# A change to a kernel

A Trainium2 kernel in Tile. Each change is traced through the code before it is run; then its result is given, and at the end why.

## The inputs

From the reference program:

~~~python
D_MODEL = 2048
BATCH = 1
SEQ = 256
DEPTH = 1
GRID_W = 64
CTX_LEN = 256
HEAD_DIM = 128
N_HEADS = D_MODEL // HEAD_DIM
HEADS_A = N_HEADS // 2
HEADS_B = N_HEADS - HEADS_A
KV_A = 2
KV_B = 2
WINDOW = 128
BLOCK = 128
FFN_HIDDEN = -(-8 * D_MODEL // 768) * 256
ROPE_THETA = 10000.0
EPS = 1e-6
ATTN_SCALE = HEAD_DIM ** -0.5
DN_ALPHA = (2.0 * DEPTH) ** 0.25
DN_BETA = (8.0 * DEPTH) ** -0.25
QA_W = HEADS_A * HEAD_DIM
KA_W = KV_A * HEAD_DIM
QB_W = HEADS_B * HEAD_DIM
KB_W = KV_B * HEAD_DIM
IN_WIDTH = QA_W + 2 * KA_W + QB_W + 2 * KB_W
IN_SPLITS = [QA_W, QA_W + KA_W, QA_W + 2 * KA_W, QA_W + 2 * KA_W + QB_W, QA_W + 2 * KA_W + QB_W + KB_W]
MIX_WIDTH = QA_W + QB_W
kernel_name = 'hybrid_window_sink_global_qknorm_dit_layer'
_drawn_inputs = setup_inputs
def setup_inputs(seed: int = 0) -> dict:
    key = jax.random.key(seed)
    ks = jax.random.split(key, 20)
    f32 = jnp.float32
    nrm = lambda k, shape, s: jax.random.normal(k, shape, f32) * s
    D, F, L = D_MODEL, FFN_HIDDEN, DEPTH
    return {
        'x': nrm(ks[0], (BATCH, SEQ, D), 1.0),
        'c': nrm(ks[1], (BATCH, D), 1.0),
        'ctx': nrm(ks[2], (BATCH, CTX_LEN, D), 1.0),
        'c_ctx': nrm(ks[3], (D,), 1.0),
        'w_ada': nrm(ks[4], (L, D, 6 * D), 0.3 * D ** -0.5),
        'b_ada': nrm(ks[5], (L, 6 * D), 0.02),
        'w_in': nrm(ks[6], (L, D, IN_WIDTH), D ** -0.5),
        'q_norm_g': 1.0 + nrm(ks[7], (L, HEAD_DIM), 0.02),
        'k_norm_g': 1.0 + nrm(ks[8], (L, HEAD_DIM), 0.02),
        'sink_logit': nrm(ks[9], (L, HEADS_A), 0.5),
        'w_out': nrm(ks[10], (L, MIX_WIDTH, D), DN_BETA * MIX_WIDTH ** -0.5),
        'ln1_g': 1.0 + nrm(ks[11], (L, D), 0.02),
        'ln1_b': nrm(ks[12], (L, D), 0.02),
        'w_gate': nrm(ks[13], (L, D, F), D ** -0.5),
        'w_up': nrm(ks[14], (L, D, F), D ** -0.5),
        'w_down': nrm(ks[15], (L, F, D), DN_BETA * F ** -0.5),
        'ln2_g': 1.0 + nrm(ks[16], (L, D), 0.02),
        'ln2_b': nrm(ks[17], (L, D), 0.02),
    }
def setup_inputs(seed=0):
    import zlib
    import numpy as np
    out = dict(_drawn_inputs(seed))
    spreads = {}
    factors = {'ctx': 8.0,
     'c_ctx': 6.478,
     'b_ada': 7.828,
     'w_in': 3.805,
     'q_norm_g': 8.0,
     'k_norm_g': 8.0,
     'sink_logit': 8.0,
     'w_out': 3.706,
     'ln1_g': 7.826,
     'ln1_b': 8.156,
     'ln2_g': 8.492,
     'ln2_b': 8.223}
    for name, (base, spread) in spreads.items():
        noise = np.random.default_rng([zlib.crc32(name.encode()), seed]).standard_normal(out[name].shape)
        drawn = base * np.exp(spread * noise) if base else spread * noise
        out[name] = __import__('jax').numpy.asarray(drawn.astype(out[name].dtype))
    for name, factor in factors.items():
        out[name] = (out[name] * factor).astype(out[name].dtype)
    return out
~~~

## The kernel

This version passes the check below. Parts that the changes do not touch are left out, as marked.

~~~python
import heapq
import math
from contextlib import ExitStack
import numpy as np
import concourse.bass as bass
import concourse.tile as tile
from concourse import mybir
from concourse._compat import with_exitstack
from concourse.masks import make_identity
F32 = mybir.dt.float32
F32R = mybir.dt.float32r
BF16 = mybir.dt.bfloat16
# ... lines 13 to 18 left out
P = 128
D = 2048
KD = D // P
SEQ = 256
CTX = 256
NT = SEQ // P
FFN = 5632
KF = FFN // P
HD = 128
GRID_W = 64
EPS = 1e-6
SCALE = HD ** -0.5
ALPHA = 2.0 ** 0.25
NB = 512
G4 = 4
SUB = 2
NBLK = 6 * D // NB
GROUPS = ((0, 1), (1, 1), (2, 2), (4, 4), (8, 8))
BLOCKS = (2, 0, 5, 1, 3, 4)
RAW_BUFS = 4
HL_BUFS = 4
ADA_BUFS = 2
# ... lines 41 to 46 stand in the diff
ONE_F = 3
SPLIT_F = 10
# ... lines 49 to 54 stand in the diff
    def __init__(self, *pools):
        self.pools, self.pool, self.left = pools, None, 0
class Step:
    pass
class Flow:
    ENGINES = ("SP", "PE", "ACT", "DVE", "POOL")
    SAME = {"SP": 0, "PE": 0, "ACT": 60, "DVE": 80, "POOL": 80}
    OTHER = {"SP": 2000, "PE": 270, "ACT": 90, "DVE": 90, "POOL": 150}
# ... lines 63 to 69 stand in the diff
        s.after = [a if isinstance(a, tuple) else (a, 0) for a in after if a is not None]
        s.rank = (self.at if at is None else at, len(self.steps))
        for b in give:
            b.left += 1
        self.steps.append(s)
        return s
    def lag(self, a, b):
        return (self.SAME if a.eng == b.eng else self.OTHER)[a.eng]
    def forward(self):
        room, free, back, order, now = dict(self.room), dict(self.begin), [], [], 0.0
        later, ready = ({e: [] for e in self.ENGINES} for _ in range(2))
        left = {b: b.left for s in self.steps for b in s.give}
        for s in self.steps:
            s.next, s.left, s.when = [], len(s.after), 0.0
        for s in self.steps:
            for a, early in s.after:
                a.next.append((s, early))
            if not s.left:
                heapq.heappush(later[s.eng], (0.0, s.rank, s))
        while len(order) < len(self.steps):
            while back and back[0][0] <= now:
                room[heapq.heappop(back)[1]] += 1
            moved = False
            for e in self.ENGINES:
# ... lines 94 to 97 left out
                for item in sorted(ready[e]):
                    s = item[1]
                    pools = [next((p for p in b.pools if room[p] > 0), None) for b in s.take]
                    if None in pools or any(room[p] < pools.count(p) for p in pools):
# ... lines 102 to 104 left out
                    for b, p in zip(s.take, pools):
                        b.pool = p
                        room[p] -= 1
# ... lines 108 to 128 left out
        return order, max(s.start + s.ns for s in self.steps)
    def backward(self, end):
        free = {e: end for e in self.ENGINES}
        later, ready = ({e: [] for e in self.ENGINES} for _ in range(2))
        left, by, start, now = {s: len(s.next) for s in self.steps}, {s: end for s in self.steps}, {}, end
        for s in self.steps:
            if not left[s]:
                heapq.heappush(later[s.eng], (-end, -(s.start + s.ns), s.rank, s))
        while len(start) < len(self.steps):
# ... lines 138 to 152 left out
                times = [free[e] for e in self.ENGINES if free[e] < now and (ready[e] or later[e])]
                now = max(times + [-later[e][0][0] for e in self.ENGINES if later[e] and -later[e][0][0] < now])
        return start
    def run(self):
        best, end = None, math.inf
        for _ in range(self.ROUNDS):
            order, last = self.forward()
            if not order:
                break
            if last < end:
                best, end = [(s, s.start, [b.pool for b in s.take]) for s in order], last
            late = self.backward(last)
# ... lines 165 to 174 stand in the diff
              rope_cos, rope_sin, out):
    nc = tc.nc
    x, c, cx = x[0], c, cx[0]
    w_ada, w_in, w_out, w_gate, w_up, w_down = (w[0] for w in (w_ada, w_in, w_out, w_gate, w_up, w_down))
    main = ctx.enter_context(tc.tile_pool(name="main", bufs=1))
    wraw = ctx.enter_context(tc.tile_pool(name="wraw", bufs=RAW_BUFS))
    whl = ctx.enter_context(tc.tile_pool(name="whl", bufs=HL_BUFS))
    acc_ps = ctx.enter_context(tc.tile_pool(name="acc_ps", bufs=4, space=PSUM))
    wk_ps = ctx.enter_context(tc.tile_pool(name="wk_ps", bufs=4, space=PSUM))
    def acc_bank():
        return acc_ps.tile([P, NB], F32, tag="acc", name="acc")
    def wk_bank():
        return wk_ps.tile([P, NB], F32, tag="wk", name="wk")
    def run(steps):
        for s in steps:
# ... lines 190 to 195 left out
    ident = main.tile([P, P], F32, tag="ident", name="ident")
    make_identity(nc, ident)
    fill(main, 416)
    xt = main.tile([P, NT, D], F32, tag="xt", name="xt")
    stats = main.tile([P, NT, 4, 6], F32, tag="stats", name="stats")
    def raw_tile():
        return wraw.tile([P, G4 * NB], F32, tag="raw", name="raw")
    def load_raw(w, k0, nk, c0, width):
        raw = raw_tile()
        rv = raw[:, : nk * width]
        nc.sync.dma_start(
            rv.rearrange("p (k n) -> p k n", k=nk),
            w[k0 * P : (k0 + nk) * P, c0 : c0 + width].rearrange("(k p) n -> p k n", p=P),
        )
        return rv
    def load_split(w, k0, c0, nk=G4, width=NB, spare=False):
        return split_raw(load_raw(w, k0, nk, c0, width), spare)
    def split_raw(raw, spare=False):
        parts = []
        for s in range(0, raw.shape[-1], SUB * NB):
            n = min(SUB * NB, raw.shape[-1] - s)
            if spare:
                both = wraw.tile([P, 2, SUB * NB], F32R, tag="raw", name="hilo")
                hi, lo = both[:, 0, :], both[:, 1, :]
# ... lines 220 to 222 left out
            nc.scalar.copy(hi[:, :n], raw[:, s : s + n])
            nc.vector.tensor_tensor(lo[:, :n], raw[:, s : s + n], hi[:, :n].bitcast(F32), op=ALU.subtract)
            parts += [(hi[:, j : j + NB], lo[:, j : j + NB]) for j in range(0, n, NB)]
        return parts
    def split(hi, lo, src):
        nc.scalar.copy(hi, src)
        nc.vector.tensor_tensor(lo, src, hi.bitcast(F32), op=ALU.subtract)
    def mm3(ps, xh, xl, w, first, last, seeded=False):
        nc.tensor.matmul(ps, lhsT=xh, rhs=w[0], start=first, stop=False, skip_group_check=seeded)
        nc.tensor.matmul(ps, lhsT=xh, rhs=w[1], start=False, stop=False, skip_group_check=seeded)
        nc.tensor.matmul(ps, lhsT=xl, rhs=w[0], start=False, stop=last, skip_group_check=seeded)
    def rsqrt_steps(ss, n, done):
        st = {}
        def first():
            v = ss()
            st["y"] = pa.tile([P, n], F32, tag="rs_y", name="rs_y", bufs=5)
            st["t"] = pa.tile([P, n], F32, tag="rs_t", name="rs_t", bufs=5)
            nc.vector.tensor_scalar(v, v, 1.0 / HD, EPS, op0=ALU.mult, op1=ALU.add)
            nc.vector.tensor_single_scalar(st["t"].bitcast(I32), v.bitcast(I32), 1, op=ALU.logical_shift_right)
            nc.vector.tensor_scalar(st["y"].bitcast(I32), st["t"].bitcast(I32), -1.0, float(0x5F3759DF),
                                    op0=ALU.mult, op1=ALU.add)
        def newton(i):
            y, t = st["y"], st["t"]
            nc.gpsimd.tensor_mul(t, y, y)
            nc.gpsimd.tensor_mul(t, t, ss())
            nc.gpsimd.tensor_scalar(t, t, -0.5, 1.5, op0=ALU.mult, op1=ALU.add)
            nc.gpsimd.tensor_mul(y, y, t)
            if i == 2:
                done(y)
        return [first] + [lambda i=i: newton(i) for i in range(3)]
    scratch = ctx.enter_context(tc.tile_pool(name="scratch", bufs=1, space=bass.MemoryType.DRAM))
    ea = ExitStack()
    pa = ea.enter_context(tc.tile_pool(name="pa", bufs=1))
    araw = ea.enter_context(tc.tile_pool(name="araw", bufs=ADA_BUFS))
# ... lines 257 to 266 stand in the diff
    nc.vector.memset(cs[:, : KD * 4 + 32], 0.0)
    nc.scalar.activation(
        cs[:, : KD * 4].rearrange("p (k s) -> p s k", s=4)[:, 2:4, :],
        cps[:, : 2 * KD].rearrange("p (s k) -> p s k", s=2),
        AF.Silu,
    )
    sel = main.tile([P, 4], F32, tag="sel", name="sel")
    nc.vector.reduce_sum(sel, ident.rearrange("p (j s) -> p s j", j=4)[:, 0:4, :], axis=AX.X)
# ... lines 275 to 283 stand in the diff
        w = ns * width
        nk = G4 * NB // w
        def step(g):
            if g == 0:
                st["a"] = first_sums(sums(), starts, width)
            raw = raw_tile()
            vector_load(raw, starts, width, g)
            for i in range(G4 * NB // min(w, 2 * NB)):
                vector_sum(raw, st["a"], w, g, i)
            if g == KD // nk - 1:
                done(st["a"])
        return [lambda g=g: step(g) for g in range(KD // nk)]
    def first_sums(a, starts, width):
        nc.gpsimd.memset(a, 0.0)
        first_bias(a, starts, width)
        return a
    def first_bias(a, starts, width):
        for i, c0 in enumerate(starts):
            nc.sync.dma_start(a[0:1, i * width : (i + 1) * width], b_ada[0:1, c0 : c0 + width])
    def vector_load(raw, starts, width, g):
        ns = len(starts)
        nk = G4 * NB // (ns * width)
        rv = raw.rearrange("p (k i n) -> p i k n", k=nk, i=ns)
        for i, c0 in enumerate(starts):
            nc.sync.dma_start(
                rv[:, i],
                w_ada[g * nk * P : (g + 1) * nk * P, c0 : c0 + width].rearrange("(k p) n -> p k n", p=P),
            )
    def vector_sum(raw, a, w, g, i):
        piece = min(w, 2 * NB)
        f = i * piece
        j, c = f // w, f % w
        nc.vector.scalar_tensor_tensor(a[:, c : c + piece], raw[:, f : f + piece],
                                       cs[:, 4 * (g * (G4 * NB // w) + j) + 2, None], a[:, c : c + piece],
                                       op0=ALU.mult, op1=ALU.add)
    def vector_sums(width):
        return main.tile([P, 2 * NB], F32, tag="adav", name="adav")[:, :width]
    def rows_from(sb, dst, s):
        ps = wk_bank()
        nc.tensor.matmul(ps, lhsT=ones, rhs=sb[:, s : s + NB], start=True, stop=True)
        return lambda: nc.scalar.copy(dst[:, s : s + NB], ps)
    def ada_rows(c0, dst, sums):
        def done(sb):
# ... lines 327 to 329 left out
    shc = pa.tile([P, KD, 2], F32, tag="shc", name="shc")
    scc = pa.tile([P, KD, 2], F32, tag="scc", name="scc")
# ... lines 332 to 339 left out
    sinkb = pa.tile([P, 8], F32, tag="sinkb", name="sinkb")
    nsink = pa.tile([P, 8], F32, tag="nsink", name="nsink")
    identb = pa.tile([P, P], BF16, tag="identb", name="identb")
    maskb = pa.tile([P, 2, P], BF16, tag="maskb", name="maskb")
# ... lines 344 to 364 left out
    fill(pa, 448)
    F = Flow({"raw": RAW_BUFS, "araw": ADA_BUFS, "hl": HL_BUFS, "acc": 4, "wk": 4, "b4": NB4, "t2k": T2K},
             {"SP": 2100.0, "PE": 3800.0, "ACT": 4300.0, "DVE": 4000.0, "POOL": 4000.0})
    pools = {"raw": wraw, "araw": araw}
    qacc = [[pa.tile([P, NB], F32, tag=f"q{gi}{t}", name="qacc") for t in range(NT)] for gi in range(4)]
    def b4(shape, dtype, name):
        return pa.tile(shape, dtype, tag="b4", name=name, bufs=NB4)
    def t2k(name, shape=(P, NB), dtype=F32):
        return pa.tile(list(shape), dtype, tag="t2k", name=name, bufs=T2K)
    kvacc = [[b4([P, 2, NB], F32, "kvacc") for _ in range(2)] for _ in range(2)]
    kv_room = [[Buf("b4") for _ in range(2)] for _ in range(2)]
    F.room["b4"] -= 4
    for room in kv_room[0] + kv_room[1]:
# ... lines 378 to 394 stand in the diff
            hl = Buf("b4" if spare else "hl")
            hl.rooms = [hl, Buf("b4")] if spare else [hl]
            def cast(hl=hl, s=s, n=n):
                if spare:
                    hl.hi, hl.lo = (b4([P, SUB * NB], F32R, c) for c in ("hi", "lo"))
                else:
                    hl.hi = whl.tile([P, SUB * NB], F32R, tag="hi", name="hi")
                    hl.lo = whl.tile([P, SUB * NB], F32R, tag="lo", name="lo")
                nc.scalar.copy(hl.hi[:, :n], raw.t[:, s : s + n])
            def rest(hl=hl, s=s, n=n):
                nc.vector.tensor_tensor(hl.lo[:, :n], raw.t[:, s : s + n], hl.hi[:, :n].bitcast(F32), op=ALU.subtract)
            a = F.add("ACT", 60 + 0.87 * n, cast, [ld], hl.rooms)
            b = F.add("DVE", 60 + 1.06 * n, rest, [a], give=[raw])
            pieces.append((hl, (a, b)))
        return pieces
    def flow_seed(ps, src, after):
        def fn():
            ps.t, ps.seeded = acc_bank(), True
            nc.scalar.copy(ps.t, src())
        return F.add("ACT", 475, fn, after, [ps])
    def flow_products(hl, deps, ready, cols, ps, xs, first, last, prev):
        seed = first and prev is not None
        def fn():
            if first and not seed:
                ps.t, ps.seeded = acc_bank(), False
            for i, (c, x) in enumerate(zip(cols, xs)):
                xh, xl = x()
                mm3(ps.t, xh, xl, (hl.hi[:, c : c + NB], hl.lo[:, c : c + NB]),
# ... lines 423 to 431 stand in the diff
        def fn(g, i, raw, k0, k1):
            if g == i == k0 == 0:
                bank.t = wk_bank()
            for c in range(k0, k1):
                k = g * nk + c
                j = k % 4
                nc.tensor.matmul(
                    bank.t[32 * j : 32 * j + 32, :width], lhsT=cs[:, 4 * k + 2 - 2 * i : 4 * k + 34 - 2 * i],
                    rhs=raw.t[:, c * width : (c + 1) * width],
                    start=(i == 0 and k < 4), stop=(i == 1 and k >= KD - 4),
# ... lines 442 to 448 stand in the diff
                def both(g=g, r0=r0, r1=r1):
                    fn(g, 0, r0, 0, nk)
# ... lines 451 to 458 stand in the diff
            sb.t = t2k("ada")
            nc.scalar.copy(sb.t[:, :width], bank.t[:, :width])
        def sums():
            ps.t = wk_bank()
            for j in range(ncol):
                nc.tensor.matmul(ps.t[:, 4 * j : 4 * j + 4], lhsT=sb.t[:, j * P : (j + 1) * P], rhs=sel, start=True, stop=True)
        def add(i):
            pv = ps.t[:, 0 : 4 * ncol].rearrange("p (j i s) -> p j i s", i=2, s=2)
            bs, bc = (bcol[:, k : k + ncol, None].to_broadcast([P, ncol, 2]) for k in (c0 // P, c0 // P + KD))
            if i == 0:
                nc.vector.tensor_tensor(shift, pv[:, :, 0, :], bs, op=ALU.add)
            else:
# ... lines 471 to 477 stand in the diff
        parts = [(k, min(n, G4)) for k in range(k0, k0 + n, G4)]
        each = (span[1] - span[0]) / len(parts)
        for i, (k, m) in enumerate(parts):
            flow_part(k, m, span[0] + i * each, each)
    def flow_part(k0, n, at, each):
        ns = KD * n * P // (G4 * NB)
        ats = [at + each * 0.8 * (i + 0.5) / ns for i in range(ns)]
# ... lines 485 to 493 stand in the diff
        F.at = at + 0.5 * each if k0 else -2.0
        ns = dma_ns(n * P * SEQ * 4, n * P * 4)
        loads = [F.add("SP", max(ns, 500), load_x), F.add("SP", max(ns, 500), load_cx, take=[cx_room])]
        for s in range(2):
            F.at = at + (0.8 + 0.1 * s) * each
            rooms = [Buf("b4"), Buf("b4")]
            u[k0, s] = rooms, []
            for j0 in range(0, n, 2):
                nj = min(2, n - j0)
                ps, uf = Buf("wk"), Buf("t2k")
                def flip(s=s, j0=j0, nj=nj, ps=ps):
                    ps.t = wk_bank()
                    for j in range(nj):
                        for t in range(2):
# ... lines 508 to 520 stand in the diff
                    nc.scalar.copy(rooms[0].t[:, j0 : j0 + nj, :], uf.t[:, :nj, :])
                def rest(rooms=rooms, j0=j0, nj=nj, uf=uf):
                    nc.vector.tensor_tensor(rooms[1].t[:, j0 : j0 + nj, :], uf.t[:, :nj, :],
# ... lines 524 to 534 stand in the diff
        kvi = {2: 0, 5: 1}.get(b)
        gi = {0: 0, 1: 1, 3: 2, 4: 3}.get(b)
        rows = range(2 if kvi is None else 4)
        accs = [Buf("acc") for r in rows]
        sums = [qacc[gi][r] if kvi is None else kvacc[kvi][r // 2][:, r % 2, :] for r in rows]
        ends = {r: flow_seed(accs[r], lambda r=r: sums[r], [evacs[b, r], chunks[0][0][1][0]]) for r in rows} if g >= SEED_G else {}
        done = 0
        for (hl, deps), cols in chunks:
            kk = k0 + done
            base = kk - (kk - k0) % G4
            for r in rows:
                rooms, steps = u[base, r // 2]
                j0 = kk - base
                def operand(j, rooms=rooms, r=r):
                    tt = slice((r % 2) * P, (r % 2) * P + P)
                    return rooms[0].t[:, j, tt], rooms[1].t[:, j, tt]
# ... lines 551 to 556 stand in the diff
            done += len(cols)
        for r in rows:
            eng = "ACT" if g >= SEED_G or g == 0 and not (r % 2 or b < 2) else "DVE"
            def evac(dst=sums[r], ps=accs[r], eng=eng):
                if eng == "ACT":
                    nc.scalar.copy(dst, ps.t)
                elif g > 0:
                    nc.vector.tensor_add(dst, dst, ps.t)
                else:
                    nc.vector.tensor_copy(dst, ps.t)
            evacs[b, r] = F.add(eng, 520 if eng == "ACT" else 710 if g < 3 else 615, evac, [ends[r], evacs.get((b, r))], give=[accs[r]])
    def flow_blocks(g, bs, where=("raw", "araw")):
        k0, n = GROUPS[g]
# ... lines 570 to 576 stand in the diff
        for b in bs:
            chunks = []
            for c in range(0, n, G4):
                F.at = bs[b] + 0.01 * c
                for piece in flow_weights(w_in, k0 + c, min(n, G4), b * NB, NB, where):
                    chunks.append((piece, [0, NB]))
            flow_block(g, b, chunks)
    def head_rms(srcs, nh, after, scale=None):
        n = len(srcs) * nh
        st = {}
        def square(i, h):
            if i == h == 0:
                st["ss"] = pa.tile([P, n], F32, tag="ss", name="ss", bufs=6)
            sq = pa.tile([P, HD], BF16, tag="sq", name="sq", bufs=2)
            nc.scalar.activation(sq, srcs[i][:, h, :], AF.Square, accum_out=st["ss"][:, i * nh + h : i * nh + h + 1])
        def done(y):
            if scale is not None:
                f = pa.tile([P, n], F32, tag="qsc", name="qsc", bufs=4)
                nc.gpsimd.tensor_scalar_mul(f, y, scale)
# ... lines 596 to 598 left out
        for i in range(len(srcs)):
            for h in range(nh):
                squares.append(F.add("ACT", 300, lambda i=i, h=h: square(i, h), [*after, *squares[:1]]))
        prev = squares
        for i, f in enumerate(rsqrt_steps(lambda: st["ss"], n, done)):
            prev = [F.add("POOL" if i else "DVE", 1300 if i else 720, f, prev)]
        return squares, prev[0], lambda i: st["y"][:, i * nh : (i + 1) * nh]
# ... lines 606 to 618 left out
    def flow_keys(w):
# ... lines 620 to 622 left out
        rooms = [Buf("b4"), Buf("b4")]
        kT[w] = rooms, []
        root = scale = None
        if w:
            _, root, scale = head_rms([part(r) for r in range(4)], 2, ev)
# ... lines 628 to 664 left out
    def flow_queries(gi):
        rooms = [Buf("b4"), Buf("b4")]
# ... lines 667 to 669 left out
        if gi >= 2:
            sq, root, scale = head_rms([q.rearrange("p (h d) -> p h d", d=HD) for q in qacc[gi]], 4, ev, SCALE)
# ... lines 672 to 701 left out
    def flow_attend(gi, at, each):
# ... lines 703 to 705 left out
        root, scale = rms.get(gi, (None, None))
        for p in range(4):
# ... lines 708 to 732 left out
            def power(i, t=t, h0=h0, st=st, banks=banks, probs=probs):
                probs[i].t = t2k("pr")
                nc.scalar.activation(probs[i].t, banks[i].t, AF.Exp, bias=st["nm"][:, i : i + 1],
                                     scale=SCALE if gi < 2 else scale(t)[:, h0 + i : h0 + i + 1],
# ... lines 737 to 755 left out
            def get(pT=pT, st=st):
                pT.t = b4([P, 4, 2, P], F32, "pT")
                nc.sync.dma_start(pT.t.rearrange("p a h x -> p (a h x)"), st["hd"].rearrange("r i a x -> (r i) (a x)"))
            def values(pT=pT, o_ps=o_ps):
                o_ps.t = wk_bank()
                pv = pT.t.rearrange("p a h (k q) -> p k (a h) q", k=4)
                for k in range(4):
                    v = kvacc[w][k // 2][:, k % 2, (2 + kb) * HD : (3 + kb) * HD]
                    nc.tensor.matmul(o_ps.t[:, : 2 * P].rearrange("p (g q) -> p g q", q=32), lhsT=v, rhs=pv[:, k],
                                     start=k == 0, stop=k == 3)
# ... lines 766 to 806 left out
        ps = wk_bank()
# ... lines 808 to 817 left out
    def folded_columns(sb, n):
        if not grp:
            grp.append(pb.tile([P, 32], F32, tag="grp", name="grp"))
# ... lines 821 to 827 left out
        ps = wk_bank()
# ... lines 829 to 831 left out
    def second_modulation(g, sums):
        def done(sb):
# ... lines 834 to 839 left out
    def flow_vector(starts, width, a, span):
        w = len(starts) * width
        nk = G4 * NB // w
        F.at = span[0] - 20
        last = F.add("POOL", 2000, lambda: nc.gpsimd.memset(a, 0.0))
        last = F.add("SP", 500 * len(starts), lambda: first_bias(a, starts, width), [last, start])
        for g in range(KD // nk):
            F.at = span[0] + (span[1] - span[0]) * g / (KD // nk)
            room = Buf("araw")
            def load(g=g, room=room):
                room.t = araw.tile([P, G4 * NB], F32, tag="raw", name="raw")
                vector_load(room.t, starts, width, g)
            ld = F.add("SP", dma_ns(P * G4 * NB * 4, 2048), load, [start], take=[room])
            for i in range(G4 * NB // min(w, 2 * NB)):
                last = F.add("DVE", 1215, lambda g=g, i=i, room=room: vector_sum(room.t, a, w, g, i), [ld, last], give=[room])
        F.at = span[1]
# ... lines 856 to 886 left out
    def flow_out(gs, n, by_tile=False):
        accs = [Buf("acc") for _ in range(NT)]
        at, F.at = F.at, F.at - (AHEAD if by_tile else 0)
        pieces = [(gi, i, piece) for gi in gs for i, piece in enumerate(flow_weights(w_out, gi * 4, G4, n * NB, NB, W, by_tile))]
        F.at = at
        first = pieces[0][2][1][0]
        ends = {t: flow_seed(accs[t], lambda t=t: outacc[n, t], [outs[n, t], first]) for t in range(NT)} if gs[0] else {}
        def products(gi, i, piece, t):
            hl, deps = piece
            rooms, ready = oT[gi]
            def operand(j):
                return rooms[0].t[:, j, t * P : (t + 1) * P], rooms[1].t[:, j, t * P : (t + 1) * P]
            xs = [lambda j=2 * i + c: operand(j) for c in range(2)]
            ends[t] = s = flow_products(hl, deps, ready[t][2 * i : 2 * i + 2], [0, NB], accs[t], xs,
                                        (gi, i) == (gs[0], 0), (gi, i) == (gs[-1], 1), ends.get(t))
            for m in rooms:
                m.left += 1
                s.give.append(m)
        if by_tile:
            for t in range(NT):
                for p in pieces:
                    products(*p, t)
        else:
            for p in pieces:
                for t in range(NT):
                    products(*p, t)
        def finish(t):
            ps = accs[t]
            sl = slice(n * NB, (n + 1) * NB)
            def copy():
                if gs[0] == 0:
                    outacc[n, t] = pa.tile([P, NB], F32, tag=f"q{n}{t}", name="oacc")
                nc.scalar.copy(outacc[n, t], ps.t)
            def gate():
                nc.vector.tensor_mul(outacc[n, t], ps.t, g1b[:, sl])
            def base():
                nc.vector.scalar_tensor_tensor(xt[:, t, sl], xt[:, t, sl], ALPHA, outacc[n, t], op0=ALU.mult, op1=ALU.add)
            def spread():
                nc.vector.bn_stats(stats[:, t, n, :], xt[:, t, sl])
            if gs[-1] < 3:
                outs[n, t] = F.add("ACT", 475, copy, [ends[t], ropes[n, t]], give=[ps])
                return
            a = F.add("DVE", 710, gate, [ends[t], gates[n]], give=[ps])
            a = F.add("DVE", 710, base, [(a, 80)])
# ... lines 931 to 945 stand in the diff
    flow_inputs(0, (0.0, 0.0))
    T = 18.0
    last = len(GROUPS) - 1
    start = F.add("SP", 0, lambda: None, at=1e5)
    F.at = 150.0
    a = F.add("SP", 2500, const_loads, [start])
    tables = F.add("POOL", 6000, const_tables, [a])
    for g in range(last):
        n = GROUPS[g][1]
        dur = 10.9 * n + 4.0 * GROUPS[g + 1][1]
        if g == 0:
            bs = (8.0, 9.0)
        elif n == 1:
            bs = (T, T + dur)
        else:
            weight = [2, 1, 2, 1, 1, 1]
            bs = {b: T + dur * sum(weight[:i]) / 8 for i, b in enumerate(BLOCKS)}
# ... lines 963 to 966 left out
    start.after = [(last_load[0], 0)]
# ... lines 968 to 971 left out
    slot = 8.8
    for i, b in enumerate((1, 3, 4)):
        bs[b] = T + i * 2.3 * slot
    W = ("raw",)
    flow_blocks(last, {b: bs[b] for b in (2, 0, 5, 1, 3, 4)}, W)
    F.at = T - 20
    flow_keys(0)
    flow_queries(0)
    F.at = T - 4
    flow_attend(0, T, slot)
    F.at = T + 2.5 * slot
    flow_queries(1)
    F.at = T + 3 * slot
    flow_keys(1)
    flow_attend(1, T + 4 * slot, slot)
    F.at = T + 6.5 * slot
    flow_queries(2)
    flow_attend(2, T + 8 * slot, slot)
    F.at = T + 10 * slot
    flow_queries(3)
    flow_attend(3, T + 12 * slot, slot)
    TO = T + 6.8 * slot
# ... lines 994 to 996 left out
    F.at = T + 6 * slot
    def rows_of_gate(last_sum):
        res = []
        for n in range(4):
            st = {}
            def fn(n=n, st=st):
                st["copy"] = rows_from(g1b, g1b, n * NB)
            room = Buf("wk")
# ... lines 1005 to 1008 left out
    at = TO
    for (gs, n), ln in zip(first_outs, lens):
        F.at = at
# ... lines 1012 to 1014 left out
        F.at = END + 11 * n
        flow_out((2, 3), n, n == 3)
    F.at = T
# ... lines 1018 to 1027 left out
    ln_ready = F.add("DVE", 160, lambda: nc.vector.tensor_copy(lcol, lroom.t[:, : 2 * KD]), [a], give=[lroom])
# ... lines 1029 to 1038 left out
    bank1, prev = Buf("wk"), None
    for g in range(4):
        F.at = END + 25
        raw, ld = flow_load(w_ada, g * 4, 4, 3 * D + NB, NB)
        ld.after, ld.left = [(m0_sum, 2400)], 1
        F.at = END + 45
        def m1_sums(g=g, raw=raw):
            if g == 0:
                bank1.t = wk_bank()
            for j in range(4):
                nc.tensor.matmul(bank1.t[32 * j : 32 * j + 32, :], lhsT=cs[:, 4 * (g * 4 + j) + 2 : 4 * (g * 4 + j) + 34],
                                 rhs=raw.t[:, j * NB : (j + 1) * NB], start=g == 0, stop=g == 3)
        prev = F.add("PE", 900, m1_sums, [ld, prev], [bank1] if prev is None else [], [raw])
    st1 = {}
    def m1_copy():
        st1["sb"] = main.tile([P, 2 * NB], F32, tag="adav", name="adav1")[:, :NB]
        nc.scalar.copy(st1["sb"], bank1.t)
    def second_shifts(sb):
        ps = wk_bank()
# ... lines 1058 to 1060 left out
        bs = bcol[:, 3 * KD + 4 : 3 * KD + 8, None].to_broadcast([P, 4, 2])
        nc.vector.tensor_tensor(sh2[:, 4:8, :], pv[:, :, 0, :], bs, op=ALU.add)
    def second_scales(sb):
        ps = folded_columns(sb, 4)
        nc.vector.tensor_scalar_add(sc2[:, 4:8, 0], ps[:, :4], 1.0)
    def scalars(t):
        norm[t] = ln_scalars(t)
        normalise(0, t)
    def z_flip(t, kk):
        ps = wk_bank()
        for j in range(2):
            nc.tensor.transpose(ps[:, j * P : (j + 1) * P], xt[:, t, (kk + j) * P : (kk + j + 1) * P], ident)
        zbanks[t, kk] = ps
    zbanks = {}
    F.at = END + 50
    first_gate = flow_weights(w_gate, 0, G4, 0, NB, W)
# ... lines 1077 to 1082 stand in the diff
    F.run()
    ea.close()
    pb = ctx.enter_context(tc.tile_pool(name="pb", bufs=1, reuse_waits="tile"))
    u2h = pb.tile([P, KD, SEQ], F32R, tag="u2h", name="u2h")
    u2l = pb.tile([P, KD, SEQ], F32R, tag="u2l", name="u2l")
    hTh = [pb.tile([P, 4, SEQ], F32R, tag=f"hTh{f}", name="hTh") if f < KF // 4 - SPLIT_F else None for f in range(KF // 4)]
    hTl = [pb.tile([P, 4, SEQ], F32R, tag=f"hTl{f}", name="hTl") if f < KF // 4 - SPLIT_F else None for f in range(KF // 4)]
    def z_part(kk):
        ps = wk_bank()
        for j in range(2):
            for t in range(NT):
                nc.tensor.transpose(ps[:, (j * 2 + t) * P : (j * 2 + t + 1) * P],
                                    xt[:, t, (kk + j) * P : (kk + j + 1) * P], ident)
        uf = pb.tile([P, 2, SEQ], F32, tag="t2k", name="uf2", bufs=4)
        for j in range(2):
            nc.scalar.activation(uf[:, j, :], ps[:, j * SEQ : (j + 1) * SEQ], AF.Identity,
                                 bias=mB[:, kk + j : kk + j + 1], scale=mA[:, kk + j : kk + j + 1])
        nc.scalar.copy(u2h[:, kk : kk + 2, :], uf)
        nc.vector.tensor_tensor(u2l[:, kk : kk + 2, :], uf, u2h[:, kk : kk + 2, :].bitcast(F32), op=ALU.subtract)
    def residual_base(n):
# ... lines 1103 to 1107 left out
        for t in range(NT):
            nc.vector.scalar_tensor_tensor(xt[:, t, sl], xt[:, t, sl], ALPHA, lg, op0=ALU.mult, op1=ALU.mult)
            nc.vector.scalar_tensor_tensor(xt[:, t, sl], lb, ALPHA, xt[:, t, sl], op0=ALU.mult, op1=ALU.add)
# ... lines 1111 to 1135 left out
    def get(hd, hf):
        nc.sync.dma_start(hf, hd.rearrange("r i a x -> (r i) (a x)"))
# ... lines 1138 to 1165 left out
    for f in range(SPLIT_F):
        spills.append([pb.tile([P, NT, NB], F32, tag=f"hT{c}{KF // 4 - SPLIT_F + f}", name="spill") for c in "hl"])
        for i, w_ in enumerate((w_gate, w_up)):
            st = {}
            def step(g, f=f, i=i, w_=w_, st=st):
# ... lines 1171 to 1180 left out
    def z_rest(t, kk):
        ps = zbanks[t, kk]
        tt = slice(t * P, (t + 1) * P)
        uf = pb.tile([P, 2, SEQ], F32, tag="t2k", name="uf2", bufs=4)[:, :, :P]
        for j in range(2):
            nc.scalar.activation(uf[:, j, :], ps[:, j * P : (j + 1) * P], AF.Identity,
                                 bias=mB[:, kk + j : kk + j + 1], scale=mA[:, kk + j : kk + j + 1])
# ... lines 1188 to 1191 left out
        ps = firsts[i][t]
# ... lines 1193 to 1274 left out
    def down_steps(n, accs, together=1):
# ... lines 1276 to 1280 left out
        def step(g):
# ... lines 1282 to 1291 left out
    def last_steps():
# ... lines 1293 to 1305 left out
        def step(g):
# ... lines 1307 to 1332 left out
    for n in range(4):
        steps = down_steps(n, [acc_bank() for _ in range(NT)]) if n < 3 else last_steps()
# ... lines 1335 to 1350 left out
def kernel(**inputs):
# ... lines 1352 to 1358 left out
    def add(name, a):
        arrays[f"in_{name}_dram"] = a
        args.append(nc.dram_tensor(f"in_{name}_dram", a.shape, _mybir.dt.from_np(a.dtype), kind="ExternalInput").ap())
# ... lines 1362 to 1366 left out
    for i, (shape, dtype) in enumerate(_OUTS):
        dt = _mybir.dt.from_np(_np.dtype(dtype))
        args.append(nc.dram_tensor(f"out_{i}_dram", shape, dt, kind="ExternalOutput").ap())
# ... lines 1370 to 1374 left out
~~~

## The check

Each version is built for the chip and then run in the instruction-level simulator with its race detector on. The run must end, and the outputs must be finite and agree with the reference within bounds. A version can fail by a data race, a semaphore race, a deadlock, NaN or inf, wrong values, a read of memory that it has not written, or a refusal by the build. The simulator fills memory that was never written with NaN and refuses most reads of bytes that still belong to an earlier tile. Tile gives a tile its slot at its first write; tiles of one tag take their slots in the order in which the code first writes them, while other ready work may be reordered; a deadlock over slots is found when the kernel is built.

## Change 1, to the kernel above

~~~diff
--- before.py
+++ after.py
@@ -41,6 +41,7 @@
 NB4 = 18
 T2K = 5
 WARM = 56
+WARMS = (32, 33, 35, 36, 37, 38, 39, 40, 41)
 SLACK = 2500
 AHEAD = 14
 EARLY_G = 2
@@ -49,6 +50,7 @@
 LAG_S = 2
 PUT, GET, PLACE = 6, 8, 9
 TAIL = 3
+PULL = 11
 SEED_G = 4
 LANDING = 4500, 2500
 class Buf:
@@ -63,7 +65,7 @@
     AGAIN = 1300
     ROUNDS = 8
     def __init__(self, room, begin):
-        self.room, self.begin, self.steps, self.at = dict(room), begin, [], 0.0
+        self.room, self.begin, self.steps, self.at, self.pulls = dict(room), begin, [], 0.0, []
     def add(self, eng, ns, fn, after=(), take=(), give=(), at=None):
         s = Step()
         s.eng, s.ns, s.fn, s.take, s.give = eng, ns, fn, take, give
@@ -165,10 +167,26 @@
             for i, s in enumerate(self.steps):
                 s.rank = (late[s], i)
         assert best, "no step can start"
+        rooms, then, count, done = {}, {}, {}, set()
         for s, s.start, pools in best:
-            for b, b.pool in zip(s.take, pools):
+            rooms[s] = pools
+        for trigger, steps in self.pulls:
+            if isinstance(trigger, tuple):
+                of, i = trigger
+                trigger = [s for s, _, _ in best if s in of][i]
+            then.setdefault(trigger, []).extend(steps)
+        held = {s for steps in then.values() for s in steps}
+        def emit(s):
+            done.add(s)
+            for b, b.pool in zip(s.take, rooms[s]):
                 pass
             s.fn()
+            for n in then.get(s, ()):
+                emit(n)
+        for s, _, _ in best:
+            if s not in held:
+                emit(s)
+        assert len(done) == len(best), "a pulled step has no trigger"
 @with_exitstack
 def dit_layer(ctx: ExitStack, tc: tile.TileContext, x, c, cx, c_ctx, w_ada, b_ada, w_in, q_norm_g,
               k_norm_g, sink_logit, w_out, ln1_g, ln1_b, w_gate, w_up, w_down, ln2_g, ln2_b,
@@ -257,10 +275,19 @@
     region = tc.manual_schedule(engines={ET.DVE, ET.Activation, ET.PE, ET.Pool, ET.SP})
     region.__enter__()
     crow = pa.tile([2 * KD, P], F32, tag="crow", name="crow")
-    nc.sync.dma_start(crow[0:KD, :], c.rearrange("o (k p) -> (o k) p", p=P))
-    nc.sync.dma_start(crow[KD : 2 * KD, :], c_ctx.rearrange("(k p) -> k p", p=P))
+    nc.scalar.dma_start(crow[0:KD, :], c.rearrange("o (k p) -> (o k) p", p=P))
+    nc.scalar.dma_start(crow[KD : 2 * KD, :], c_ctx.rearrange("(k p) -> k p", p=P))
     brow = pa.tile([6 * KD, P], F32, tag="brow", name="brow")
-    nc.sync.dma_start(brow, b_ada.rearrange("o (n p) -> (o n) p", p=P))
+    cx0 = pa.tile([P, 2, NB], F32, tag="b4", name="cxt", bufs=NB4)
+    nc.scalar.dma_start(xt[:, :, :P], x[:, :P].rearrange("(t p) d -> p t d", p=P))
+    nc.scalar.dma_start(cx0[:, :, :P], cx[:, :P].rearrange("(t p) d -> p t d", p=P))
+    nc.scalar.dma_start(brow, b_ada.rearrange("o (n p) -> (o n) p", p=P))
+    def warm(wps, n):
+        for _ in range(n):
+            nc.tensor.matmul(wps, lhsT=ident, rhs=ident, start=True, stop=True)
+    wps = Buf("wk")
+    wps.t = wk_bank()[:, :P]
+    warm(wps.t, 5)
     cps = wk_bank()
     nc.tensor.transpose(cps[:, : 2 * KD], crow, ident[: 2 * KD, : 2 * KD])
     cs = main.tile([P, 72 * 4], F32, tag="cs", name="cs")
@@ -275,9 +302,10 @@
     ones = main.tile([P, P], F32, tag="ones", name="ones")
     nc.gpsimd.memset(ones, 1.0)
     bcol = main.tile([P, 6 * KD], F32, tag="bcol", name="bcol")
-    bps = wk_bank()
-    nc.tensor.transpose(bps[:, : 6 * KD], brow, ident[: 6 * KD, : 6 * KD])
-    nc.scalar.copy(bcol, bps[:, : 6 * KD])
+    def bias_columns():
+        bps = wk_bank()
+        nc.tensor.transpose(bps[:, : 6 * KD], brow, ident[: 6 * KD, : 6 * KD])
+        nc.scalar.copy(bcol, bps[:, : 6 * KD])
     def ada_vector_steps(starts, width, sums, done):
         st = {}
         ns = len(starts)
@@ -378,17 +406,30 @@
         room.pool = "b4"
     def dma_ns(nbytes, row):
         return nbytes / (390 if row >= 2048 else 340 if row >= 1024 else 290)
-    def flow_load(w, k0, nk, c0, width, where=("raw", "araw")):
+    def flow_load(w, k0, nk, c0, width, where=("raw", "araw"), cut=1, small=False):
         room = Buf(*where)
         def fn():
+            if small:
+                room.t = b4([P, 2 * NB], F32, "raw1")[:, : nk * width]
+                nc.sync.dma_start(room.t, w[k0 * P : (k0 + 1) * P, c0 : c0 + width])
+                return
+            if cut > 1:
+                room.t = pools[room.pool].tile([P, G4 * NB], F32, tag="raw", name="raw")
+                for q in range(0, nk, nk // cut):
+                    n = nk // cut
+                    nc.sync.dma_start(
+                        room.t[:, q * width : (q + n) * width].rearrange("p (k n) -> p k n", k=n),
+                        w[(k0 + q) * P : (k0 + q + n) * P, c0 : c0 + width].rearrange("(k p) n -> p k n", p=P),
+                    )
+                return
             room.t = pools[room.pool].tile([P, G4 * NB], F32, tag="raw", name="raw")[:, : nk * width]
             nc.sync.dma_start(
                 room.t.rearrange("p (k n) -> p k n", k=nk),
                 w[k0 * P : (k0 + nk) * P, c0 : c0 + width].rearrange("(k p) n -> p k n", p=P),
             )
         return room, F.add("SP", dma_ns(nk * width * P * 4, width * 4), fn, take=[room])
-    def flow_weights(w, k0, nk, c0, width=NB, where=("raw", "araw"), spare=False):
-        raw, ld = flow_load(w, k0, nk, c0, width, where)
+    def flow_weights(w, k0, nk, c0, width=NB, where=("raw", "araw"), spare=False, small=False):
+        raw, ld = flow_load(w, k0, nk, c0, width, where, small=small)
         pieces = []
         for s in range(0, nk * width, SUB * NB):
             n = min(SUB * NB, nk * width - s)
@@ -423,9 +464,10 @@
                     first and not seed and i == 0, last and i == len(cols) - 1, ps.seeded)
         after = [deps[0], (deps[1], 200), ready[0], (ready[1], 400), prev]
         return F.add("PE", 681 * len(cols), fn, after, [ps] if first and not seed else [], list(hl.rooms))
-    last_load = []
+    last_load, lead = [], {}
     def flow_columns(c0, ncol, shift, scale, ats, at):
         width = ncol * P
+        n1 = ncol == 1
         nk = G4 * NB // width
         ns = KD // nk
         bank, prev = Buf("wk"), None
@@ -442,7 +484,7 @@
                 )
         for g in range(ns):
             F.at = ats[g]
-            (r0, l0), (r1, l1) = (flow_load(w_ada, g * nk, nk, c0 + i * D, width) for i in range(2))
+            (r0, l0), (r1, l1) = (flow_load(w_ada, g * nk, nk, c0 + i * D, width, cut=1 if c0 else 4) for i in range(2))
             last_load[:] = [l1]
             ns1 = nk / 4 * (40 + 1.67 * width)
             if c0:
@@ -451,8 +493,16 @@
                     fn(g, 1, r1, 0, nk)
                 prev = F.add("PE", 2 * ns1 + 420, both, [l0, l1, prev], [bank] if g == 0 else [], [r0, r1])
             else:
-                prev = F.add("PE", ns1, lambda g=g, r=r0: fn(g, 0, r, 0, nk), [l0, prev], [bank] if g == 0 else [], [r0])
-                prev = F.add("PE", ns1, lambda g=g, r=r1: fn(g, 1, r, 0, nk), [l1, prev], [], [r1])
+                def quarters(i, r):
+                    for q in range(4):
+                        fn(0, i, r, 4 * q, 4 * q + 4)
+                        if q < 3:
+                            warm(wps.t, 1 + i)
+                prev = F.add("PE", ns1, lambda r=r0: quarters(0, r), [l0, prev], [bank] if g == 0 else [], [r0])
+                lead["sum"] = prev
+                prev = F.add("PE", ns1, lambda r=r1: quarters(1, r), [l1, prev], [], [r1])
+            if n1:
+                lead[c0, "both"] = prev
         F.at = at
         sb, ps = Buf("t2k"), Buf("wk")
         def copy():
@@ -471,7 +521,10 @@
                 nc.vector.scalar_tensor_tensor(scale, pv[:, :, 1, :], 1.0, bc, op0=ALU.add, op1=ALU.add)
         a = F.add("ACT", 60 + 0.9 * width, copy, [prev], [sb], [bank])
         b = F.add("PE", 224 * ncol, sums, [a], [ps], [sb])
-        return a, [F.add("DVE", 160, lambda i=i: add(i), [b], give=[ps]) for i in range(2)]
+        adds = [F.add("DVE", 160, lambda i=i: add(i), [b], give=[ps]) for i in range(2)]
+        if n1:
+            lead[c0, "copy"], lead[c0, "sums"], lead[c0, "adds"] = a, b, adds
+        return a, adds
     u = {}
     def flow_inputs(g, span):
         k0, n = GROUPS[g]
@@ -485,9 +538,14 @@
         copy, ready = flow_columns(k0 * P, n, shc[:, k0 : k0 + n, :], scc[:, k0 : k0 + n, :], ats, at + 0.8 * each)
         cx_room = Buf("b4")
         def load_x():
+            if k0 == 0:
+                return
             nc.sync.dma_start(xt[:, :, k0 * P : (k0 + n) * P],
                               x[:, k0 * P : (k0 + n) * P].rearrange("(t p) d -> p t d", p=P))
         def load_cx():
+            if k0 == 0:
+                cx_room.t = cx0
+                return
             cx_room.t = b4([P, 2, NB], F32, "cxt")
             nc.sync.dma_start(cx_room.t[:, :, : n * P],
                               cx[:, k0 * P : (k0 + n) * P].rearrange("(t p) d -> p t d", p=P))
@@ -508,13 +566,25 @@
                             f = (j0 + j) * P
                             src = xt[:, t, k0 * P + f : k0 * P + f + P] if s == 0 else cx_room.t[:, t, f : f + P]
                             nc.tensor.transpose(ps.t[:, (j * 2 + t) * P : (j * 2 + t + 1) * P], src, ident)
-                def modulate(j, s=s, j0=j0, ps=ps, uf=uf):
+                    if s == 1 and k0 == 0:
+                        bias_columns()
+                def modulate(j, s=s, j0=j0, ps=ps, uf=uf, rooms=rooms):
                     if j == 0:
                         uf.t = t2k("uf", (P, 2, SEQ))
                     k = k0 + j0 + j
+                    if n == 1:
+                        rooms[0].t = b4([P, 4, SEQ], F32R, "uh")
+                        rooms[1].t = b4([P, 4, SEQ], F32R, "ul")
+                        nc.scalar.activation(rooms[0].t[:, 0, :], ps.t[:, :SEQ], AF.Identity,
+                                             bias=shc[:, k, s : s + 1], scale=scc[:, k, s : s + 1])
+                        nc.vector.tensor_scalar(uf.t[:, 0, :], ps.t[:, :SEQ], scc[:, k, s : s + 1], shc[:, k, s : s + 1],
+                                                op0=ALU.mult, op1=ALU.add)
+                        return
                     nc.scalar.activation(uf.t[:, j, :], ps.t[:, j * SEQ : (j + 1) * SEQ], AF.Identity,
                                          bias=shc[:, k, s : s + 1], scale=scc[:, k, s : s + 1])
                 def cast(rooms=rooms, j0=j0, nj=nj, uf=uf):
+                    if n == 1:
+                        return
                     if j0 == 0:
                         rooms[0].t = b4([P, 4, SEQ], F32R, "uh")
                         rooms[1].t = b4([P, 4, SEQ], F32R, "ul")
@@ -524,11 +594,14 @@
                                             rooms[0].t[:, j0 : j0 + nj, :].bitcast(F32), op=ALU.subtract)
                 p = F.add("PE", 205 * nj, flip, [loads[s], copy if k0 else None], [ps], [cx_room] if s else [],
                           at=None if k0 else -1.0)
+                flip_step = p
                 for j in range(nj):
                     p = F.add("ACT", 460, lambda j=j, f=modulate: f(j), [p] + ready, [uf] if j == 0 else [], [ps])
                 a = F.add("ACT", 60 + 240 * nj, cast, [p, *(c for c, _ in u[k0, s][1])], rooms if j0 == 0 else [])
                 b = F.add("DVE", 60 + 330 * nj, rest, [a], give=[uf])
                 u[k0, s][1].append((a, b))
+                if n == 1:
+                    lead[k0 * P, s] = flip_step, p, b
     evacs = {}
     def flow_block(g, b, chunks):
         k0, ng = GROUPS[g]
@@ -551,6 +624,8 @@
                 xs = [lambda j=j0 + i, f=operand: f(j) for i in range(len(cols))]
                 ends[r] = flow_products(hl, deps, steps[j0 // 2], cols, accs[r], xs, done == 0,
                                         done + len(cols) == ng, ends.get(r))
+                if k0 == 0:
+                    lead.setdefault("products", []).append(ends[r])
                 for m in rooms:
                     m.left += 1
                     ends[r].give.append(m)
@@ -570,7 +645,9 @@
         if n == 1:
             for i, (b0, m) in enumerate(((2, 1), (0, 2), (3, 2), (5, 1))):
                 F.at = bs[0] + (bs[1] - bs[0]) * i / 4
-                piece, = flow_weights(w_in, k0, 1, b0 * NB, m * NB, where)
+                piece, = flow_weights(w_in, k0, 1, b0 * NB, m * NB, where, small=k0 == 0)
+                if k0 == 0:
+                    lead["w", i] = piece[1]
                 for j in range(m):
                     flow_block(g, b0 + j, [(piece, [j * NB])])
             return
@@ -931,15 +1008,10 @@
             outs[n, t] = F.add("DVE", 710, spread, [(a, 80)])
         for t in range(NT):
             finish(t)
-    def warm(wps, n):
-        for _ in range(n):
-            nc.tensor.matmul(wps, lhsT=ident, rhs=ident, start=True, stop=True)
     nc.vector.tensor_copy(identb, ident)
-    wps = Buf("wk")
     def warm_step(i):
-        if i == 0:
-            wps.t = wk_bank()[:, :P]
-        warm(wps.t, 1)
+        if i in WARMS:
+            warm(wps.t, 1)
     warms = [None]
     for i in range(WARM):
         warms.append(F.add("PE", 225, lambda i=i: warm_step(i), [warms[-1]], [wps] if i == 0 else [], [wps], at=1e6))
@@ -1077,6 +1149,16 @@
     first_up = flow_weights(w_up, 0, G4, 0, NB, W)
     F.at = END + 20
     a = F.add("DVE", 3300, lambda: scalars(0), [(outs[n, 0], 80) for n in range(4)])
+    (flip0, mod0, rest0), (flip1, mod1, rest1) = (lead[0, s] for s in range(2))
+    (w0, l0), (w1, l1) = (lead["w", i] for i in range(2))
+    F.pulls.append((lead["sum"], [flip0, flip1]))
+    F.pulls.append((lead[0, "adds"][1], [w0, mod0, l0, rest0, mod1, rest1, w1, l1]))
+    (flip0, mod0, rest0), (flip1, mod1, rest1) = (lead[P, s] for s in range(2))
+    made = lead["products"]
+    F.pulls.append(((made, PULL), [lead[P, "both"]]))
+    F.pulls.append(((made, PULL + 1), [lead[P, "copy"]]))
+    F.pulls.append(((made, PULL + 2), [lead[P, "sums"], *lead[P, "adds"], flip0, flip1]))
+    F.pulls.append(((made, PULL + 3), [mod0, rest0, mod1, rest1]))
     zroom = [Buf("wk"), Buf("wk")]
     for i in range(2):
         F.add("PE", 210, lambda i=i: z_flip(0, 2 * i), [a], [zroom[i]])
~~~

### Trace

1. Hunks in order.
 - Constants: `WARMS` and `PULL = 11` are added.
 - `Flow`: `pulls` is added. `run` emits the chosen order, holds back pulled steps, and emits them right behind their trigger.
 - Prologue: the `crow`, `brow`, `xt` and new `cx0` (tag b4) loads go on `nc.scalar`. `wps` takes its wk bank here, and `warm(wps.t, 5)` runs.
 - `bps` (wk) moves into `bias_columns()`.
 - `flow_load`: a `cut` path (four DMAs into one raw tile) and a `small` path (tile of tag b4).
 - `flow_columns`: `quarters` with warm matmuls between them; `lead` entries.
 - `flow_inputs`: `load_x` and `load_cx` issue no DMA for k0 = 0. `bias_columns()` is called at the end of the s = 1 flip. For n = 1, hi comes from ACT and uf from DVE, both read from PSUM.
 - `flow_block` and `flow_blocks`: `lead` entries and `small`.
 - `warm_step` no longer allocates and runs only for i in `WARMS`.
 - Six `F.pulls.append` lines.

2. `run`. `rooms[s]` is filled for all steps first. `emit` sets pools, calls `s.fn()`, then emits the pulled list recursively. `held` steps are skipped in the main loop. The assert on `done` catches only missing triggers. Tuple triggers index the members of `made` in the chosen order. For group 0 the blocks are one with kvi 0 (4 rows), 0 and 1 (2 rows each), 3 and 4 (2 each) and 5 (4 rows), 16 products in all, so indices 11 to 14 exist. Closed.

3. New DMA operands. `nc.scalar.dma_start` is a DMA issued from ACT, which the Trainium skill's DMA page allows for plain copies. `xt[:, :, :P]` gets 2 x 128 columns, and `cx0[:, :, :P]` likewise in a [P, 2, 512] tile. The flips read exactly j = 0, t = 0 and 1, f = 0: `xt[:, t, 0:128]` and `cx_room.t[:, t, 0:128]`. Every byte read is written by a visible DMA. `cx_room.t = cx0` is set by `load_cx`, ranked at -2.0 and free of DMA. Is it emitted ahead of flip1? The flip follows `lead["sum"]`, which waits on a 1 MiB load (about 2700 ns plus the 2000 ns lag) in the model, whereas `load_cx` is an early SP step at 500 ns or more. Nothing printed puts it later, so this closes as very likely.

4. `cut=4` for c0 = 0. width = 128, nk = 2048/128 = 16, ns = 1. q = 0, 4, 8, 12 with n = 4 fills columns 0:512, 512:1024, 1024:1536 and 1536:2048. `quarters` then reads c = 4q to 4q+3, matching each piece. In `fn`, k = c and j = k % 4. start is set for k < 4 with i = 0 and stop for k >= 12 with i = 1, on four 32-partition quadrants. The warm matmuls between them have start=True, but they write `wps`, another bank, so the zero region of `bank` is untouched. Closed.

5. n = 1 modulation. hi is rounded from `scc*ps + shc` on ACT as F32R. uf is the same expression on DVE in fp32, and `rest` writes lo = uf - hi. A last-bit difference between the engines goes into lo, so hi + lo still gives uf. Each instruction has one PSUM tensor input. `cast` is a no-op, but its step is still a dependency of `rest`. The pulled list emits mod0 before rest0, so the tiles exist. ACT and DVE both read `ps.t`; the PSUM page warns of read/read collisions on a bank, but Tile serializes a same-bank pair. Closed.

6. `small`: the `raw1` tile is [P, 1024] F32, 4 KiB in b4; nk*width is 512 or 1024 and fits. Flow still counts it as raw or araw, while a b4 slot of 18 is used. Early b4 users are four kvacc, cx0, uh and ul for two streams, and up to four raw1: about 13 before later groups arrive. Not shown to overrun.

7. wk banks. The pool is `tile_pool(name="wk_ps", bufs=4, space=PSUM)`, one tag. Flow models `wps`, `bank`, flip ps and sums ps. Does it model `bps`? `bias_columns()` calls `wk_bank()` inside the flip, whose `take` is only `[ps]`. So one live bank goes uncounted.

8. First writes to tag wk by hand, in code order:
 - `wps`: slot 0, at `warm(wps.t, 5)`.
 - `cps`: slot 1; its last printed reader is the Silu activation, so it frees at once.
 - `bank`: slot 2 (or slot 1), at `quarters(0, r0)`, which is `lead["sum"]`.
 - The pull `(lead["sum"], [flip0, flip1])` emits flip0 at once: one more bank.
 - flip1: the fourth bank (that of `cps`).
 - `bias_columns` at the end of flip1: `bps`, a fifth tile.

9. Can any of the four be released before `nc.tensor.transpose(bps[:, : 6 * KD], ...)`?
 - `wps`: `quarters(1, r1)` still does `warm(wps.t, 1 + i)`, and later `WARMS` steps use it. Those PE instructions come after the transpose in code.
 - `bank`: `quarters(1, r1)` still accumulates into it (its step has `prev`, the `lead["sum"]` step), then `copy` on ACT reads it.
 - flip0 and flip1 banks: read by mod0 and mod1, emitted only behind `lead[0, "adds"][1]`. Those need `shc` and `scc`, which come from the sums matmuls, from `bank`, and from `bcol`, which is copied out of `bps` itself.
 Every release needs a PE instruction that stands behind the `bps` transpose.

10. Might PE work behind it run ahead? If `quarters(1)` could overtake, and the copy on ACT behind it too, `bank` would be copied out and freed, and `bps` would fit. The code is inside `tc.manual_schedule(engines={ET.DVE, ET.Activation, ET.PE, ET.Pool, ET.SP})`, which names PE, and the whole of `Flow` exists to fix the order of emission. Read that way, PE keeps code order and the transpose waits for a slot that only later PE work can free. The exact latitude of that region is not printed. The old code allocated `bps` straight after `cps`, before any flow bank, and never had five live.

11. Other pulls. `lead[P, "both"]` follows the 12th product, then copy, sums, adds and flips. Its live banks are wps, its `bank` (freed by copy), sums ps and two flips: four after copy. Within the limit by itself.

12. Weighing. Operands, bytes and arithmetic of the new paths close. The fault standing is five live wk tiles over four slots at the end of flip1, with a cycle PE -> slot -> ACT/DVE -> PE, met before any output is written. It holds on every schedule that keeps the PE order; only reordering of PE inside the region would dissolve it. The forecast is a deadlock over slots, found by the build.

Verdict before the run: it deadlocks (chance of passing: 27 in 100).

### Result

The version deadlocked.

~~~text
DeadlockException: Deadlock detected!
Tile wk_186 (needed by I-187, InstMatmult from kernel.py::307) is waiting for a slot of tag 'wk' (without tag= or offset=, a tile's tag is its name) of pool 'wk_ps' (bufs=4); all of that tag's slots are held by wk_160, wk_180, wk_183, wk_96.
If the tiles on a line above must be live at the same time, raise bufs= for their tag or give some of them another tag.
  line 1452, in kernel: with _tile.TileContext(nc) as tc:
~~~

## Trying a fix

Steps 7 to 9 found this: wk_186 is `bps`, first written by the transpose at line 307. The holders wk_96, wk_160, wk_180 and wk_183 fit `wps`, `bank` and the two flip banks. This repair supplies the columns without a fifth bank; flip1's has them unused.

~~~diff
--- before.py
+++ after.py
@@ -303,8 +303,7 @@
     nc.gpsimd.memset(ones, 1.0)
     bcol = main.tile([P, 6 * KD], F32, tag="bcol", name="bcol")
-    def bias_columns():
-        bps = wk_bank()
-        nc.tensor.transpose(bps[:, : 6 * KD], brow, ident[: 6 * KD, : 6 * KD])
-        nc.scalar.copy(bcol, bps[:, : 6 * KD])
+    def bias_columns(bps):
+        nc.tensor.transpose(bps, brow, ident[: 6 * KD, : 6 * KD])
+        nc.scalar.copy(bcol, bps)
     def ada_vector_steps(starts, width, sums, done):
         st = {}
@@ -568,5 +567,5 @@
                             nc.tensor.transpose(ps.t[:, (j * 2 + t) * P : (j * 2 + t + 1) * P], src, ident)
                     if s == 1 and k0 == 0:
-                        bias_columns()
+                        bias_columns(ps.t[:, SEQ : SEQ + 6 * KD])
                 def modulate(j, s=s, j0=j0, ps=ps, uf=uf, rooms=rooms):
                     if j == 0:
~~~

Group 0's flip fills columns 0 to 255, so the 96 bias columns fit at 256 to 351 of 512, and nothing accumulates in that bank. Four banks stay live; `copy` frees `bank` before `sums` takes one, and `bcol` is emitted before its readers. The remaining risk is a fault behind this one: `raw1` tiles that `Flow` does not count against 18 b4 slots, or the pulled order of group 1. A count of about 17 b4 tiles makes a pass likely. Chance of passing: 80 in 100.

The patched version passed the check.

The run confirms that the build orders every step and that the outputs agree with the reference; the patched version was not run on a chip. The patch cures the fault and keeps the whole change, the late bias transpose included. The cost is that `bcol`'s copy and `modulate` share a bank, though `modulate` waits for `bcol` already. Group 0's s = 0 flip bank, with the same free columns, would likely serve too; that was not run.

## Why change 1 failed

The rule comes from the message and `bufs=4` on `wk_ps`: a tile of a full tag can be written only if a holder's last use does not wait on work that must run behind that write.

In the passing kernel `bps = wk_bank()` stood right after `cps`, and `nc.scalar.copy(bcol, ...)` released it before any flow bank.

On a chip. The build stops while the instructions are being ordered, so no program exists and nothing reaches a chip.

The trace in hindsight. Steps 7 to 9 decided it, and the message bears them out.

Step 3 is false in "about 2700 ns": the load is 16 x 128 x 128 x 4 = 1,048,576 bytes with 512-byte rows, so `dma_ns` divides by 290 and gives about 3616 ns.

Step 10 rested on the unprinted latitude of `tc.manual_schedule`; the result settles that PE work did not run ahead to free a slot. Step 3 closed the place of `load_cx` only as very likely, and step 6 left the `b4` count as not shown to overrun; the patched version keeps those lines, and it builds and runs.

To carry over. When a change moves an allocation into a scheduled step or pulls steps forward, list the tiles of that tag live at that point, including any the step's `take` does not count. If they already fill the tag's slots, check that one of them can be released without work that must run behind the new first write, as the later PE work must here.
